# A change to a kernel

A Trainium2 kernel in Tile. Each change is traced through the code before it is run; then its result is given, and at the end why.

## The inputs

From the reference program:

~~~python
D_MODEL = 1024
BATCH = 1
SEQ = 512
DEPTH = 2
N_MIXERS = 2
N_POOL_LAYERS = (DEPTH + 1) // 2
N_ATTN_LAYERS = DEPTH // 2
ALPHA = (2.0 * DEPTH) ** 0.25
BETA = (8.0 * DEPTH) ** -0.25
LN_EPS = 1e-5
POOL_WINDOWS = (2, 4, 8, 16)
N_GROUPS = len(POOL_WINDOWS)
GROUP_W = D_MODEL // N_GROUPS
HEAD_DIM = 64
N_HEADS = D_MODEL // (2 * HEAD_DIM)
V_DIM = 2 * HEAD_DIM
D_ATTN = N_HEADS * V_DIM
Q_BLOCK = 128
NUM_BUCKETS = 32
MAX_EXACT = NUM_BUCKETS // 2
MAX_DISTANCE = 128
D_FF = ((int(math.ceil(8 * D_MODEL / 3)) + 255) // 256) * 256
kernel_name = "hybrid_pool_diffattn_deepnorm"
_drawn_inputs = setup_inputs
def setup_inputs(seed: int = 0) -> dict:
    key = jax.random.key(seed)
    ks = jax.random.split(key, 20)
    f32 = jnp.float32
    nrm = lambda k, s: jax.random.normal(k, s, f32)
    x = nrm(ks[0], (BATCH, SEQ, D_MODEL))
    pool_w = nrm(ks[1], (N_POOL_LAYERS, N_GROUPS, GROUP_W, GROUP_W)) * (GROUP_W ** -0.5) * BETA
    pool_scale = 1.0 + 0.02 * nrm(ks[2], (N_POOL_LAYERS, D_MODEL))
    w_qk = nrm(ks[3], (N_ATTN_LAYERS, D_MODEL, 2 * D_ATTN)) * (D_MODEL ** -0.5)
    w_v = nrm(ks[4], (N_ATTN_LAYERS, D_MODEL, D_ATTN)) * (D_MODEL ** -0.5) * BETA
    w_qkv = jnp.concatenate([w_qk, w_v], axis=-1)
    w_o = nrm(ks[5], (N_ATTN_LAYERS, D_ATTN, D_MODEL)) * (D_ATTN ** -0.5) * BETA
    lam_p = 0.1 * nrm(ks[6], (N_ATTN_LAYERS, 4, HEAD_DIM))
    subln_g = 1.0 + 0.02 * nrm(ks[7], (N_ATTN_LAYERS, V_DIM))
    rel_table = 0.5 * nrm(ks[8], (NUM_BUCKETS, N_HEADS))
    w_gate = nrm(ks[9], (DEPTH, D_MODEL, D_FF)) * (D_MODEL ** -0.5) * BETA
    w_up = nrm(ks[10], (DEPTH, D_MODEL, D_FF)) * (D_MODEL ** -0.5) * BETA
    w_down = nrm(ks[11], (DEPTH, D_FF, D_MODEL)) * (D_FF ** -0.5) * BETA
    ln_mix_g = 1.0 + 0.02 * nrm(ks[12], (DEPTH, D_MODEL))
    ln_mix_b = 0.02 * nrm(ks[13], (DEPTH, D_MODEL))
    ln_ffn_g = 1.0 + 0.02 * nrm(ks[14], (DEPTH, D_MODEL))
    ln_ffn_b = 0.02 * nrm(ks[15], (DEPTH, D_MODEL))
    return {"x": x, "pool_w": pool_w, "pool_scale": pool_scale, "w_qkv": w_qkv, "w_o": w_o,
            "lam_p": lam_p, "subln_g": subln_g, "rel_table": rel_table, "w_gate": w_gate,
            "w_up": w_up, "w_down": w_down, "ln_mix_g": ln_mix_g, "ln_mix_b": ln_mix_b,
            "ln_ffn_g": ln_ffn_g, "ln_ffn_b": ln_ffn_b}
def setup_inputs(seed=0):
    import zlib
    import numpy as np
    out = dict(_drawn_inputs(seed))
    spreads = {}
    factors = {'pool_scale': 8.0, 'subln_g': 8.0}
    for name, (base, spread) in spreads.items():
        noise = np.random.default_rng([zlib.crc32(name.encode()), seed]).standard_normal(out[name].shape)
        drawn = base * np.exp(spread * noise) if base else spread * noise
        out[name] = __import__('jax').numpy.asarray(drawn.astype(out[name].dtype))
    for name, factor in factors.items():
        out[name] = (out[name] * factor).astype(out[name].dtype)
    return out
~~~

## The kernel

This version passes the check below. Parts that the changes do not touch are left out, as marked.

~~~python
import math
from contextlib import ExitStack
import ml_dtypes
import numpy as np
import concourse.bass as bass
import concourse.tile as tile
from concourse import mybir
from concourse._compat import with_exitstack
from concourse.masks import make_identity
F32 = mybir.dt.float32
F32R = mybir.dt.float32r
BF16 = mybir.dt.bfloat16
# ... lines 13 to 15 left out
S = 512
# ... lines 17 to 20 left out
SB = S // P
FB = FF // P
HEADS = 8
# ... lines 24 to 41 left out
RAWS = 5
HALF = FB // 2
DOWN = ("P1", "Q5", "P6", "Q3", "P7", "P2", "Q4")
# ... lines 45 to 50 left out
ORDER = "f0 f1 f2 f3 p3 f4 p4 f5 p5 p6 p7 p8 p9 p10".split()
# ... lines 52 to 56 left out
AFFINE = {("P6", 2): (0, 1), ("P6", 3): (1, 1), ("Q3", 1): (2, 0), ("Q3", 2): (3, 0)}
GATE = ("P1", "Q5", "P6", "Q3", "P7", "P2", "Q4")
BEGUN = ("P6", "Q5", "P7", "Q3", "Q4")
BY_DMA = (0, 3, 4, 5)
PAIRS = [(0, 2), (2, 2), (4, 2), (6, 2), (8, 2), (10, 1)]
@with_exitstack
def trunk(ctx, tc, x, wall, pscale, lam_p, subln, table, lng, lnb, band, first, onehot, out):
    nc = tc.nc
    keep = ctx.enter_context(tc.tile_pool(name="keep", bufs=1))
    ps = ctx.enter_context(tc.tile_pool(name="ps", bufs=8, space=bass.MemoryType.PSUM))
    dram = ctx.enter_context(tc.tile_pool(name="dram", bufs=1, space=bass.MemoryType.DRAM))
    def bank(name):
        return ps.tile([P, 512], F32, tag="bank", name=name)
    xt = keep.tile([P, 2, 2, KB, 256], F32R, name="xt")
    def region(name):
        return keep.tile([P, 8192], F32R, tag="region", name=name)
    pooled = region("pooled").rearrange("p (i k t) -> p i k t", i=2, k=KB)
    ph, pl = pooled[:, 0], pooled[:, 1]
    def weight_pair(name):
        return tuple(
            keep.tile([P, 1024], F32R, tag=f"w{q}", name=f"{name}{q}", bufs=WBUFS) for q in "hl"
        )
    first_pair = weight_pair("pw0")
    res = keep.tile([P, SB, D], F32, name="res")
    def load_x(s):
        for d in range(2):
            c = slice(d * 512, (d + 1) * 512)
            nc.sync.dma_start(out=res[:, s, c], in_=x[s * P : (s + 1) * P, c])
    parts = {}
    raws = {}
    fetched = [0]
    divided = [0]
    attn = 2 + 3 * FB
    vrow = {c: attn + 2 * c for c in range(4)}
    qrow = attn + 8
    def rows_of_ffn(layer, c):
        g = list(range(c, c + 2 * EARLY[layer]))
        g += [c + 4 * k + i for k in PRE for i in (0, 3)]
        for kind, i in units(layer):
            g += [c + 2 * i + j for j in range(2)] if kind == "f" else [c + 4 * i + j for j in range(4)]
        return g + list(range(c + 2 * FB, c + 3 * FB))
    order_of_rows = (
        [vrow[0], vrow[0] + 1, vrow[3], vrow[3] + 1, qrow, qrow + 1, vrow[0], vrow[0] + 1]
        + [qrow + 2, qrow + 3, vrow[2], vrow[2] + 1]
        + list(range(qrow + 4, qrow + 2 * HEADS))
    )
    rows_of_wall = [0, 1] + rows_of_ffn(0, 2)
    attn = len(rows_of_wall)
    mixw = qrow + 2 * HEADS
    rows_of_wall += order_of_rows
    last_rows = len(rows_of_wall)
    rows_of_wall += [mixw + r for r in (4, 2, 3, 5, 6, 7)]
    rows_of_wall += rows_of_ffn(1, qrow + 3 * HEADS)
    total = len(rows_of_wall)
    added = {attn + 6 + r: vrow[1] + r for r in range(2)}
    added.update({last_rows + 1 + r: mixw + 6 + r for r in range(2)})
    by_dma = {attn + c for c in (9, *range(12, 24))}
    by_dma |= {last_rows + c for c in BY_DMA}
    def fetch(upto):
        while fetched[0] < min(upto, total):
            c = fetched[0]
            raws[c] = keep.tile([P, 1024], F32, tag="raw", name=f"raw{c}", bufs=RAWS)
            nc.sync.dma_start(out=raws[c], in_=wall[rows_of_wall[c]])
            if c in added:
                nc.gpsimd.dma_start(out=raws[c], in_=wall[added[c]], accum_op=ALU.add)
            fetched[0] += 1
    def split(dst_h, dst_l, src, scale=1.0, low=None):
        if scale != 1.0:
            nc.scalar.mul(dst_h, src, scale)
            nc.vector.scalar_tensor_tensor(
                dst_l, src, scale, dst_h.bitcast(F32), op0=ALU.mult, op1=ALU.subtract
            )
        else:
            nc.scalar.copy(dst_h, src)
            (low or nc.vector).tensor_tensor(dst_l, src, dst_h.bitcast(F32), op=ALU.subtract)
    def ready(upto, low=None):
        while divided[0] < min(upto, total):
            c = divided[0]
            fetch(c + RAWS)
            h, l = weight_pair(f"w{c}")
            raw = raws.pop(c)
            if c in by_dma:
                nc.scalar.copy(h, raw)
                nc.scalar.mul(l, raw, -1.0)
                nc.gpsimd.dma_start(
                    out=l, in_=wall[rows_of_wall[c]].bitcast(F32R), accum_op=ALU.add
                )
            else:
                split(h, l, raw, low=low)
            parts[c] = (h, l)
            divided[0] += 1
    def weights(c):
        ready(c + 1)
        return parts[c]
    def mm3(acc, a, b, start, stop):
        (ah, al), (bh, bl) = a, b
        nc.tensor.matmul(acc, ah, bh, start=start, stop=False)
        nc.tensor.matmul(acc, ah, bl, start=False, stop=False)
        nc.tensor.matmul(acc, al, bh, start=False, stop=stop)
    ident = keep.tile([P, P], F32, name="ident")
    make_identity(nc, ident)
    mhalf = keep.tile([P, 1], F32, name="mhalf")
    nc.gpsimd.memset(mhalf, -0.5)
    eps_t = keep.tile([P, 1], F32, name="eps_t")
    nc.gpsimd.memset(eps_t, EPS)
# ... lines 162 to 176 left out
    def residual(s, d, acc, scale=ALPHA):
        z = res[:, s, d * 512 : (d + 1) * 512]
        nc.vector.scalar_tensor_tensor(z, z, scale, acc, op0=ALU.mult, op1=ALU.add)
# ... lines 180 to 185 left out
    def spread_of(n, s):
        mv = keep.tile([P, 2], F32, tag="mv", name=f"mv{n}_{s}", bufs=2)
        nc.vector.bn_aggr(mv, stats.pop((n, s)))
        rs = keep.tile([P, 1], F32, tag="rs", name=f"rs{n}_{s}", bufs=2)
        nc.vector.tensor_scalar(rs, mv[:, 1:2], scalar1=EPS, scalar2=None, op0=ALU.add)
        nc.gpsimd.tensor_tensor(rs, rs, mhalf, op=ALU.pow)
        scales[n, s] = (mv, rs)
    def norm(n, s, done=None):
        if (n, s) not in scales:
            spread_of(n, s)
        mv, rs = scales.pop((n, s))
        z = res[:, s, :]
        if not done:
            nc.vector.tensor_scalar(
                z, z, scalar1=mv[:, 0:1], scalar2=rs, op0=ALU.subtract, op1=ALU.mult
# ... lines 201 to 203 left out
        halves = [slice(d * 512, (d + 1) * 512) for d in range(2)]
        for c in halves:
            nc.vector.scalar_tensor_tensor(
                z[:, c], z[:, c], mv[:, 0:1], gb[:, 0, c], op0=ALU.subtract, op1=ALU.mult
            )
        for c in halves:
            nc.vector.scalar_tensor_tensor(
                z[:, c], z[:, c], rs, gb[:, 1, c], op0=ALU.mult, op1=ALU.add
            )
            done(s, c)
    def affine(n, s, d=None):
# ... lines 215 to 217 left out
        nc.vector.tensor_tensor(z, z, gb[:, 0, c], op=ALU.mult)
        nc.vector.tensor_tensor(z, z, gb[:, 1, c], op=ALU.add)
    turns = {}
    def transposed(n, s):
        turns[n, s] = [bank(f"pt{n}_{s}_{i}") for i in range(2)]
        for kk in range(KB):
            nc.tensor.transpose(
                turns[n, s][kk // 4][:, kk % 4 * P : (kk % 4 + 1) * P],
                res[:, s, kk * P : (kk + 1) * P],
                ident,
            )
    def turned(n, s, kept=None):
        for i, pt in enumerate(turns.pop((n, s))):
# ... lines 231 to 244 left out
            split(*(xt[:, s // 2, j, 4 * i : 4 * i + 4, o : o + P] for j in range(2)), y)
    def turned_apart(n, s):
# ... lines 247 to 257 left out
        def in_full(i):
            for k in range(4):
                a, bias, scale = affine_of(i, k)
                nc.vector.tensor_scalar(
                    ys[i][:, k, :], a, scalar1=scale, scalar2=bias, op0=ALU.mult, op1=ALU.add
# ... lines 263 to 269 left out
        for i in (1, 0):
            nc.vector.tensor_tensor(ls[i], ys[i], hs[i].bitcast(F32), op=ALU.subtract)
# ... lines 272 to 278 left out
    def tall_step(step):
# ... lines 280 to 282 left out
        else:
            nc.gpsimd.dma_start(out=talls[0], in_=two_rows(step), accum_op=ALU.add)
    lines = dram.tile([HEADS, LINE], F32, name="lines")
    ctx.enter_context(tc.manual_schedule())
    with tc.tile_pool(name="pool", bufs=1) as pp:
# ... lines 288 to 291 left out
        nc.scalar.dma_start(out=d0, in_=first)
# ... lines 293 to 295 left out
        fetch(1)
        load_x(2)
        fetch(2)
        load_x(3)
        fetch(3)
# ... lines 301 to 314 left out
        xnh, xnl = (
            xt[:, i].rearrange("p a k s -> p (a k s)").rearrange("p (s d) -> p s d", s=SB)
            for i in range(2)
        )
        def split_x(s, d, low=None):
            c = slice(d * 512, (d + 1) * 512)
            split(xnh[:, s, c], xnl[:, s, c], res[:, s, c], low=low)
# ... lines 322 to 325 left out
        warm = bank("warm")
# ... lines 327 to 331 left out
        split(fh[:16, :, 0:16], fl[:16, :, 0:16], d0)
        split_x(0, 1)
        split(sch, scl, scrow)
# ... lines 335 to 338 left out
        def scale_weights(c):
            raw = raws[c]
            for j in range(2):
                r = raw[:, j * 512 : (j + 1) * 512].rearrange("p (k e) -> p k e", k=2)
                nc.vector.tensor_tensor(
# ... lines 344 to 346 left out
                    op=ALU.mult,
                )
        def pool_weights(c):
            h, l = weight_pair(f"pw{c}") if c else first_pair
            split(h, l, raws.pop(c))
# ... lines 352 to 356 left out
        made = {(0, g): bank(f"pool0_{g}") for g in range(4)}
        def spread():
            for c in range(2):
                scb.append(bank(f"sc{c}"))
# ... lines 361 to 383 left out
        def split_pooled(half, *groups):
            for g in groups:
                c = slice(half * 256, (half + 1) * 256)
                split(
# ... lines 388 to 392 left out
        def mixed(s, *ds):
            if s not in mixes:
                mixes[s] = [bank(f"mix{s}_{d}") for d in range(2)]
# ... lines 396 to 418 left out
        for g in range(4):
            made[1, g] = bank(f"pool1_{g}")
# ... lines 421 to 445 left out
        line = pp.tile([HEADS, LINE], F32, name="line")
        far = pp.tile([HEADS, 1], F32, name="far")
        nc.gpsimd.memset(line[:, NEAR:], 0.0)
        split(tbh, tbl, tb)
# ... lines 450 to 453 left out
        lines_bank = bank("lines")
# ... lines 455 to 483 left out
    def ffn(layer, late):
# ... lines 485 to 490 left out
        tt = nc.vector.tensor_tensor
        with tc.tile_pool(name=f"ffn{layer}", bufs=1) as fp:
# ... lines 493 to 505 left out
            def fetch_item(j):
                p, i = items[j]
                w = 512 * PAIRS[i][1]
                t = keep.tile([P, 1024], F32, tag="raw", name=f"r{layer}_{j}", bufs=RAWS)[:, :w]
                src = {"P1": 0, "P2": 2, "Q3": 3}
                if p in src:
                    nc.sync.dma_start(out=t, in_=block(i, src[p]))
                else:
                    m = {"Q5": 0, "P6": 3, "P7": 1, "Q4": 2}[p]
                    nc.sync.dma_start(out=t, in_=tsum[m, i, :, :w])
                drops[j] = t
            def refill():
                while held[0] < RAWS:
                    if fetched[0] < c1:
                        fetch(fetched[0] + 1)
# ... lines 521 to 544 left out
            def pair_chunks(k):
# ... lines 546 to 562 left out
                for w in order_of.split(", "):
# ... lines 564 to 576 left out
            halves = {j: parts[c0 + j] for j in range(divided[0] - c0)}
            finished = set(halves)
# ... lines 579 to 581 left out
            def advance(upto, strict=False):
                upto = min(upto, len(chunks))
                while not all(j in finished for j in range(upto)):
# ... lines 585 to 588 left out
                    if kind == "sum":
                        tt(t, raws[pair[0]], raws[pair[1]], op=ALU.add)
                    elif kind == "cast":
                        halves[j] = weight_pair(f"g{layer}_{j}")
                        nc.scalar.copy(halves[j][0], t)
                    else:
                        h, l = halves[j]
                        tt(l, t, h.bitcast(F32), op=ALU.subtract)
                        finished.add(j)
# ... lines 598 to 605 left out
            def product(acc, j, lo, hi, apart=None):
                h, l = halves[j]
                if apart:
                    for i, (w, e, ks) in enumerate(apart):
                        for k in ks:
                            nc.tensor.matmul(
                                wide(acc, lo, hi), (h, l)[w][:, k * P : (k + 1) * P],
                                x_at(k, lo, hi)[e], start=i == 0 and k == ks[0],
                                stop=i == len(apart) - 1 and k == ks[-1],
                            )
                    return
                for k in range(KB):
                    mm3(
                        wide(acc, lo, hi),
                        (h[:, k * P : (k + 1) * P], l[:, k * P : (k + 1) * P]),
                        x_at(k, lo, hi),
                        k == 0,
                        k == KB - 1,
                    )
            def gated(f, pg, pu):
                sg = keep.tile([P, S], F32, tag="y", name=f"sg{layer}_{f}", bufs=2)
                nc.scalar.activation(sg, pg, AF.Silu)
                tt(hid[:, f, :], sg, pu, op=ALU.mult)
# ... lines 629 to 633 left out
            def sums_of_x():
                r0, r1 = second_half
                r2, r3 = spare(5), spare(16)
                def whole(t, a, b):
                    tt(t, quarter(a, 0, b).bitcast(F32), quarter(a, 1, b).bitcast(F32), op=ALU.add)
                def high(m, t):
                    nc.scalar.copy(xs[:, m, 0], t)
                def low(m, t):
                    tt(xs[:, m, 1], t, xs[:, m, 0].bitcast(F32), op=ALU.subtract)
# ... lines 643 to 646 left out
                tt(r1, r0, r1, op=ALU.subtract)
                high(0, r1)
                tt(r0, r2, r0, op=ALU.subtract)
                high(2, r0)
                yield
                tt(r2, r1, r2, op=ALU.subtract)
# ... lines 653 to 655 left out
                tt(r3, r3, r2, op=ALU.add)
# ... lines 657 to 667 left out
            def load_terms(k):
# ... lines 669 to 681 left out
                nc.gpsimd.dma_start(out=t[:, 0], in_=src[:, :, 1], accum_op=ALU.add)
                terms[k] = t
            def sum_terms(k):
                t = terms.pop(k)
                tt(t[:, 1, 1], t[:, 0, 0], t[:, 1, 1], op=ALU.add)
                tt(t[:, 1, 0], t[:, 1, 1], t[:, 1, 0], op=ALU.add)
# ... lines 688 to 702 left out
            def sum_hidden(k):
                first, second = hid[:, k, :256], hid[:, k, 256:]
# ... lines 705 to 707 left out
                tt(u[:, 0, :], first, second, op=ALU.subtract)
                tt(second, second, a22, op=ALU.subtract)
                tt(u[:, 1, :], a12, first, op=ALU.subtract)
                tt(u[:, 1, :], u[:, 1, :], second, op=ALU.add)
# ... lines 712 to 714 left out
                tt(v[:, :, 1, :], u, v[:, :, 0, :].bitcast(F32), op=ALU.subtract)
# ... lines 716 to 721 left out
            def split_item(j):
                w = 512 * PAIRS[items[j][1]][1]
                h, l = (t[:, :w] for t in weight_pair(f"d{layer}_{j}"))
                split(h, l, drops.pop(j))
                made[j] = (h, l)
            def left(j):
# ... lines 728 to 731 left out
                if p in ("P7", "Q3"):
                    nc.gpsimd.dma_start(out=t.bitcast(F32), in_=ssum[:, 0 if p == "P7" else 1, :, r, :])
                else:
                    q = slice(r.start + HALF, r.stop + HALF)
                    src = {
                        "P1": hid[:, r, :256], "Q5": hid[:, r, 256:], "P6": hid[:, r, :256],
                        "P2": hid[:, q, :256], "Q4": hid[:, q, 256:],
                    }[p]
                    if p == "P6":
                        tt(src, hid[:, r, 256:], src, op=ALU.subtract)
                    split(t[:, 0], t[:, 1], src)
# ... lines 743 to 752 left out
            accs = [(bank(f"g{layer}_{f}"), bank(f"u{layer}_{f}")) for f in range(early)]
# ... lines 754 to 758 left out
            def half_product(acc, j, left, start, stop, high_first=False):
                h, l = halves[j]
# ... lines 761 to 775 left out
            lefts = {
                "P1": [quarter(0, i, 0) for i in range(2)],
                "P2": [quarter(0, i, 1) for i in range(2)],
                "Q4": [quarter(1, i, 1) for i in range(2)],
            }
            for m, p in enumerate(("Q5", "P6", "P7", "Q3")):
# ... lines 782 to 796 left out
            for lo in (0, 256):
                for f in range(early):
                    for i in range(2):
# ... lines 800 to 804 left out
                        product(accs[f][i], number[f, i], lo, lo + 256, way)
# ... lines 806 to 817 left out
                if not lo:
                    for k in PRE:
                        pre_a[k], b = bank(f"A{layer}_{k}"), bank(f"B{layer}_{k}")
# ... lines 821 to 825 left out
                        half_product(b, number[k, 5, "pair"], lefts["P2"], True, True, True)
                        turn_late()
                        tt(g, both(b), g, op=ALU.add)
                        next(sums)
                    bankB = b
            def plain(f):
                k = f // 2
                j = number[f, 0]
                a = (bank(f"g{layer}_{f}"), bank(f"u{layer}_{f}"))
                for i in range(2):
                    product(a[i], j + i, 0, S, by_part if f == i == 0 else None)
# ... lines 837 to 841 left out
                if f < SB:
# ... lines 843 to 849 left out
            def strassen(k):
                names = {"P1": "A", "P6": "A", "P7": "A", "Q4": "A", "Q5": "C", "Q3": "C", "P2": "B"}
                begun = k in PRE
                banks = {"A": pre_a[k] if begun else bank(f"A{layer}_{k}"), "C": bank(f"C{layer}_{k}")}
                banks["B"] = bankB
                rows = hid[:, k : k + HALF + 1 : HALF, :]
                first, second = rows[:, :, :256], rows[:, :, 256:]
                def tile_of(i):
                    return keep.tile([P, S], F32, tag="y", name=f"sg{layer}_{k}_{i}", bufs=2)
                for p in BEGUN if begun else GATE:
                    acc = banks[names[p]]
                    j = number[k, GATE.index(p), "pair"]
                    half_product(
                        acc, j, lefts[p], p in ("P1", "Q5"), p in ("Q4", "Q3", "P2")
# ... lines 864 to 867 left out
                    elif p == "Q5":
                        nc.scalar.copy(second, acc)
                    elif p == "P6":
                        nc.scalar.copy(first, acc)
                    elif p == "Q3":
# ... lines 873 to 875 left out
                        tt(first, acc, first, op=ALU.subtract)
                    elif p == "P7":
                        tt(second, second, acc, op=ALU.subtract)
                    elif p == "P2":
# ... lines 880 to 885 left out
                    if p == "Q3":
                        behind.extend(sum_hidden(i) for i in SPARED if SPARED[i] == k)
                    if p == "P2":
                        nc.scalar.activation(both(g0), acc, AF.Silu)
                    elif p == "Q4":
                        tt(first, both(g0), first, op=ALU.mult)
                        tt(second, both(g1), second, op=ALU.mult)
# ... lines 893 to 903 left out
            def add_to(s, d, acc, scale=1.0, op=ALU.add):
                z = res[:, s, d * 512 : (d + 1) * 512]
                nc.vector.scalar_tensor_tensor(z, z, scale, acc, op0=ALU.mult, op1=op)
            def multiply(j, accs, which):
                p, i = items[j]
                wh, wl, h, l = made[j]
                first = p in ("P1", "Q5", "P2") and i == 0
                last = i == len(PAIRS) - 1
                m = PAIRS[i][1]
                for s in which:
                    for k in range(m):
                        r = slice(s * P, (s + 1) * P)
                        c = slice(k * 512, (k + 1) * 512)
                        for e, (x, y) in enumerate(((h, wh), (h, wl), (l, wh))):
                            nc.tensor.matmul(
                                accs[s], x[:, k, r], y[:, c],
                                start=first and k == 0 and e == 0,
                                stop=last and k == m - 1 and e == 2,
# ... lines 922 to 926 left out
            for p in DOWN:
                j0 = DOWN.index(p) * len(PAIRS)
                if p in ("P2", "Q4") and not final:
                    tall_step(0 if p == "P2" else 1)
                if p in ("P1", "Q5", "P2"):
                    banks[p] = [bank(f"{p}_{layer}_{s}") for s in range(2)]
                accs = banks[{"P1": "P1", "Q5": "Q5", "Q3": "Q5", "P2": "P2"}.get(p, "P1")]
                together = len(PAIRS) - (tail if p == "Q4" else 0)
                for i in range(together):
                    j = j0 + i
                    prepare(j + 5, j + 4)
                    if p == "Q4":
# ... lines 939 to 946 left out
                    if (p, i) == ("Q4", 2) and not final:
                        tall_step(2)
                    multiply(j, accs, range(2))
                    if (p, i) == ("Q5", 1):
# ... lines 951 to 955 left out
                for s in range(2):
                    if p == "P1":
                        add_to(s, 0, accs[s], ALPHA)
                    elif p == "Q5":
                        add_to(2 + s, 1, accs[s], ALPHA)
                    elif p == "P6":
                        add_to(s, 1, accs[s], ALPHA, op=ALU.subtract)
                    elif p == "Q3":
                        add_to(s, 1, accs[s])
                        stat(n, s, 1)
                    elif p == "P7":
                        add_to(2 + s, 1, accs[s], op=ALU.subtract)
                        stat(n, 2 + s, 1)
                    elif p == "P2":
                        add_to(s, 0, accs[s])
                        stat(n, s, 0)
                    elif p == "Q4":
# ... lines 973 to 994 left out
    def attention():
        n = 2
        with tc.tile_pool(name="attn", bufs=1) as ap:
# ... lines 998 to 1007 left out
            vals = ap.tile([P, SB, D], F32, name="vals")
# ... lines 1009 to 1011 left out
            nc.gpsimd.dma_start(out=short, in_=two_rows(2), accum_op=ALU.add)
# ... lines 1013 to 1019 left out
            def scalars():
                lj = ap.tile([P, HD], F32, name="lj")
                le = ap.tile([P, 2], F32, name="le")
                for i in range(2):
                    nc.vector.tensor_tensor_reduce(
                        out=lj, in0=lp[:, 2 * i, :], in1=lp[:, 2 * i + 1, :], op0=ALU.mult,
                        op1=ALU.add, scale=1.0, scalar=0.0, accum_out=le[:, i : i + 1],
# ... lines 1027 to 1029 left out
                nc.vector.tensor_scalar(
                    nlam, le[:, 1:2], scalar1=le[:, 0:1], scalar2=-LAMBDA_INIT,
                    op0=ALU.subtract, op1=ALU.add,
                )
                nc.vector.tensor_scalar(
                    gcol, gcol, scalar1=1.0 - LAMBDA_INIT, scalar2=None, op0=ALU.mult
# ... lines 1036 to 1039 left out
            lefts = {
                "P1": xt[:, 0, :, :4], "P2": xt[:, 0, :, 4:], "Q4": xt[:, 1, :, 4:],
                "P6": sums[:, 0], "Q5": sums[:, 1], "Q3": sums[:, 2], "P7": sums[:, 3],
            }
            slots = {h: whole[:, h] for h in range(HEADS)}
# ... lines 1045 to 1049 left out
            def sum_at(p, lo, hi):
                if p in ("Q5", "P7"):
                    return columns(lo, 0 if p == "Q5" else 2, hi - lo)
                if p == "P6":
# ... lines 1054 to 1057 left out
            places = {"Q5": (0, 0), "P6": (0, 1), "P7": (1, 0), "Q3": (1, 1)}
# ... lines 1059 to 1063 left out
            vs, qk, soft, outs, mid, biases, maps = {}, {}, {}, {}, {}, {}, {}
            def values(p, r, accs, w):
                wh, wl = w
                xh, xl = (lefts[p][:, i] for i in range(2))
                for s in range(2):
                    t = slice(s * P, (s + 1) * P)
                    for q in range(2):
                        kk = 2 * r + q
                        c = slice(q * 512, (q + 1) * 512)
                        for e, (a, b) in enumerate(((xh, wh), (xh, wl), (xl, wh))):
                            nc.tensor.matmul(
                                accs[s], a[:, kk, t], b[:, c],
                                start=p in ("P1", "Q5", "P2") and kk + e == 0,
                                stop=p in ("Q4", "Q3", "P2") and (kk, e) == (3, 2),
# ... lines 1078 to 1081 left out
            def split_values(h):
                vh = ap.tile([P, SB, P], F32R, tag="vh", name=f"vh{h}")
                vl = ap.tile([P, SB, P], F32R, tag="vl", name=f"vl{h}")
                split(vh, vl, vals[:, :, h * P : (h + 1) * P])
# ... lines 1086 to 1096 left out
            def split_query(h, nm, acc):
# ... lines 1098 to 1102 left out
                else:
                    hh, ll = (slots[6 if nm == "q" else 7][:, i, :] for i in range(2))
                split(hh, ll, acc, -(HD**-0.5) if nm == "q" else 1.0)
# ... lines 1106 to 1124 left out
            def scores(h, *qs):
                (qh, ql), (kh, kl) = qk[h, "q"], qk[h, "k"]
                accs = [bank(f"s{h}_{qs[0]}_{c}") for c in range(2)]
                outs = {}
                for n, q in enumerate(qs):
                    wide = max((q + 1) * P, 256)
                    outs[q] = [acc[:, 256 * n : 256 * n + wide] for acc in accs]
                for i, (a, b) in enumerate(((qh, kh), (ql, kh), (qh, kl))):
                    for q in qs:
                        for c in range(2):
                            r = slice(c * HD, (c + 1) * HD)
                            nc.tensor.matmul(
                                outs[q][c], a[r, q * P : (q + 1) * P],
                                b[r, : outs[q][c].shape[-1]],
# ... lines 1139 to 1141 left out
                for q in qs:
                    maps[h, q] = [o[:, : (q + 1) * P] for o in outs[q]]
            def softmax(h, q):
# ... lines 1145 to 1147 left out
                for c in range(2):
                    p = soft[h][c][:, OFF[q] : OFF[q] + w]
                    nc.vector.tensor_tensor_reduce(
                        out=p, in0=accs[c], in1=biases[h][:, w - 1 :: -1] if w < S else biases[h][:, ::-1],
                        op0=ALU.add, op1=ALU.min, scale=1.0, scalar=3.0e38,
# ... lines 1153 to 1158 left out
            def combine(h, q):
# ... lines 1160 to 1163 left out
                nc.vector.tensor_scalar(
                    p1[:, r], p1[:, r], scalar1=sm[:, q, 1:2], scalar2=nlam,
                    op0=ALU.mult, op1=ALU.mult,
                )
                nc.vector.scalar_tensor_tensor(
                    p0[:, r], p0[:, r], sm[:, q, 0:1], p1[:, r], op0=ALU.mult, op1=ALU.add
                )
            def transposed(h):
                a = soft.pop(h)[0]
                for nb, ks in enumerate(((0,), (3, 1), (2,))):
                    pt = bank(f"at{h}_{nb}")
                    o = 0
                    for k in ks:
                        for q in range(k, SB):
                            nc.tensor.transpose(
                                pt[:, o : o + P],
                                a[:, OFF[q] + k * P : OFF[q] + (k + 1) * P],
                                ident,
                            )
                            o += P
                    at = AOFF[ks[0]] + (P if ks[0] == 3 else 0)
                    split(ah[:, at : at + o], al[:, at : at + o], pt[:, :o])
            def mix(h):
                vh, vl = vs.pop(h)
                acc = bank(f"o{h}")
                for k in range(SB):
                    w0 = max((SB - k) * P, 256)
                    mm3(
# ... lines 1192 to 1195 left out
                        k == SB - 1,
# ... lines 1197 to 1201 left out
                split(sh, sl, sq, low=nc.gpsimd if h < HEADS - 1 else None)
                outs[h] = (acc, sh, sl)
            def root(h):
                acc, sh, sl = outs[h]
                ss = bank(f"ss{h}")
                nc.tensor.matmul(ss, ones, sh, start=True, stop=False)
                nc.tensor.matmul(ss, ones, sl, start=False, stop=True)
                rs = ap.tile([P, S], F32, tag="rso", name=f"rso{h}")
                nc.scalar.activation(rs, ss, AF.Ln, bias=eps_t, scale=1.0 / (2 * HD))
                nc.scalar.activation(rs, rs, AF.Exp, scale=-0.5)
                outs[h] = (acc, rs)
            def two(t):
                return t.rearrange("p (a t) -> p a t", a=2)
            def scaled(h):
                acc, rs = outs[h]
                tt = nc.vector.tensor_tensor
                nc.vector.scalar_tensor_tensor(rs, acc, gcol, rs, op0=ALU.mult, op1=ALU.mult)
                first, second = (rs[:, 256 * a : 256 * a + 256] for a in range(2))
                def halves(t):
                    return t.rearrange("p (a t) -> p a t", a=2)
                if h < 4:
                    nc.scalar.copy(comps[:, 0, h], first)
                    nc.scalar.copy(sum_at("Q5", h, h + 1)[:, 0], halves(second))
# ... lines 1225 to 1240 stand in the diff
                    whole[:, 4:6, i, :256].bitcast(F32).rearrange("p h (a t) -> p h a t", a=2)
                    for i in range(2)
                )
                nc.vector.tensor_tensor(t, a, b, op=ALU.add)
                nc.vector.tensor_tensor(t, t, sum_at("P6", 0, 2), op=ALU.add)
            def split_sum(p, lo, hi):
                a, b = places[p]
                h, l = (
                    xt[:, a, i, 4 * b + lo : 4 * b + hi].rearrange("p h (a t) -> p h a t", a=2)
                    for i in range(2)
                )
                split(h, l, sum_at(p, lo, hi))
            def left_of(p, j, e, t):
                r = slice(t * P, (t + 1) * P)
                if p == "P1":
                    return comps[:, e, j, r]
                if p in places:
                    a, b = places[p]
                    return xt[:, a, e, 4 * b + j, r]
                if p == "Q4":
                    r = slice(256 + t * P, 256 + (t + 1) * P)
                return slots[4 + j][:, e, r]
            wsum, wparts, apart = [], {}, {}
            def sum_step(step):
                if not wsum:
                    wsum.append(keep.tile([P, 2, D], F32, tag="gb", name="wsum"))
                if step in (0, 2):
                    r = mixw + step
                    nc.sync.dma_start(
                        out=wsum[0], in_=wall[r : r + 2].rearrange("r p t -> p r t")
                    )
                    return
                r = mixw + (2 if step == 1 else 6)
                for i in range(2):
                    nc.gpsimd.dma_start(out=wsum[0][:, i], in_=wall[r + i], accum_op=ALU.add)
            def sum_weights(p, i, low=None):
                h, l = weight_pair(f"o{p}{i}")
                split(h, l, wsum[0][:, i], low=low)
                wparts[p, i] = (h, l)
            def sum_cast(p, i):
                wparts[p, i] = weight_pair(f"o{p}{i}")
                nc.scalar.copy(wparts[p, i][0], wsum[0][:, i])
            def sum_low(p, i, engine=None):
                h, l = wparts[p, i]
                (engine or nc.vector).tensor_tensor(
                    l, wsum[0][:, i], h.bitcast(F32), op=ALU.subtract
                )
            def begin_apart():
                for i in range(2):
                    r = last_rows + 1 + i
                    fetch(r + 1)
                    apart[i] = raws.pop(r)
                    nc.gpsimd.dma_start(out=apart[i], in_=wall[mixw + i], accum_op=ALU.add)
            def apart_weights(p, i, low=None):
                h, l = weight_pair(f"o{p}{i}")
                split(h, l, apart[i], low=low)
                wparts[p, i] = (h, l)
                if p == "P6":
                    nc.gpsimd.dma_start(out=apart[i], in_=wall[mixw + 4 + i], accum_op=ALU.add)
            def row_weights(p, i):
                c = where[0]
                wparts[p, i] = weights(c)
                where[0] += 1
                if c == last_rows:
                    divided[0] += 2
                    where[0] += 2
            def product(p, js, accs, ts=(0, 1), by_term=False):
                todo = [(e, t, j) for t in ts for j in js for e in range(3)]
                if by_term:
                    todo.sort(key=lambda x: x[0])
                for e, t, j in todo:
                    w = wparts[p, j // 2][e == 1]
                    nc.tensor.matmul(
                        accs[t], left_of(p, j, e // 2, t), w[:, j % 2 * 512 : j % 2 * 512 + 512],
                        start=p in ("P1", "Q5", "P2") and (j, e) == (0, 0),
                        stop=p in ("Q4", "Q3", "P2") and (j, e) == (3, 2),
                        skip_group_check=True,
                    )
            def read(s, d, acc, scale=1.0, op=ALU.add):
                z = res[:, s, d * 512 : (d + 1) * 512]
                nc.vector.scalar_tensor_tensor(z, z, scale, acc, op0=ALU.mult, op1=op)
            def whole_x(t, a, b):
                nc.vector.tensor_tensor(
                    t, xt[:, a, 0, 4 * b : 4 * b + 4].bitcast(F32),
                    xt[:, a, 1, 4 * b : 4 * b + 4].bitcast(F32), op=ALU.add,
                )
            def high(m, t):
                nc.scalar.copy(sums[:, m, 0], t)
            def low(m, t):
                nc.vector.tensor_tensor(
                    sums[:, m, 1], t, sums[:, m, 0].bitcast(F32), op=ALU.subtract
# ... lines 1332 to 1334 left out
            def pair_of(name, raw):
                h, l = weight_pair(name)
                split(h, l, raw)
# ... lines 1338 to 1340 left out
            va = [bank(f"va{s}") for s in range(2)]
# ... lines 1342 to 1348 left out
            vb = [bank(f"vb{s}") for s in range(2)]
            w = take(2)
            for r in range(2):
                values("P2", r, vb, w[r])
# ... lines 1353 to 1355 left out
            combined(r1, r0, r1, ALU.subtract)
            combined(r0, r2, r0, ALU.subtract)
            combined(r2, r1, r2, ALU.subtract)
            accs = [bank(f"{nm}0") for nm in "qk"]
# ... lines 1360 to 1368 left out
            nc.gpsimd.dma_start(out=tall, in_=two_rows(3), accum_op=ALU.add)
            for s in range(2):
                combined(part(0, 0, s), va[s], part(0, 0, s), ALU.add)
# ... lines 1372 to 1374 left out
            for r in range(2):
                values("P6", r, va, wide6[r])
# ... lines 1377 to 1379 left out
            combined(r3, r3, r2, ALU.add)
# ... lines 1381 to 1387 left out
                nc.scalar.copy(part(1, 1, s), va[s])
            low(2, r3)
            load_gb(1)
            ready(where[0] + 2)
            for r in range(2):
                values("Q4", r, va, wide4[r])
            vc = [bank(f"vc{s}") for s in range(2)]
            w = take(2)
            for s in range(2):
                nc.scalar.copy(part(1, 0, s), va[s])
            ready(where[0] + 2)
            for r in range(2):
                values("Q5", r, vc, w[r])
            ah, al = (ap.tile([P, AW], F32R, tag=t, name=t) for t in ("ah", "al"))
            for t in (ah, al):
                nc.gpsimd.memset(t[:, :P].bitcast(F32), 0.0)
            last = HEADS - 1
            for h in range(HEADS):
                if h > 0:
                    combine(h - 1, 3)
                if h > 0:
                    split_values(h - 1)
                if h == 0:
# ... lines 1411 to 1418 stand in the diff
                    begin_apart()
                if h > 0:
                    accs = [bank(f"{nm}{h}") for nm in "qk"]
                    w = take(2)
                    if h < last:
                        ready(where[0] + {1: 3}.get(h, 1))
                    else:
                        for i in range(2):
                            sum_weights("P1", i)
                        sum_step(1)
                        row_weights("P2", 0)
                    query(accs[0], w[0])
                    split_query(h, "q", accs[0])
                    if h > 1:
                        root(h - 2)
                    query(accs[1], w[1])
                    if h < last:
                        ready(where[0] + {1: 4}.get(h, 2))
                    if h > 1:
                        scaled(h - 2)
                    split_query(h, "k", accs[1])
                    if h == 1:
                        w = take(2)
                        for r in range(2):
                            values("Q3", r, vc, w[r])
                        for s in range(2):
                            combined(part(0, 1, s), vc[s], part(0, 1, s), ALU.subtract)
# ... lines 1446 to 1451 stand in the diff
                    softmax(h, q)
                if h == 0:
                    for s in range(2):
                        combined(part(1, 1, s), vc[s], part(1, 1, s), ALU.subtract)
                for q in (2, 3):
                    scores(h, q)
                if h == last:
                    sum_cast("Q5", 0)
                combine(h, 0)
                if h > 0:
                    mix(h - 1)
                softmax(h, 2)
                combine(h, 1)
                softmax(h, 3)
                combine(h, 2)
            c = [bank(f"woc{t}") for t in range(2)]
            product("P1", (0, 1), c)
            combine(last, 3)
# ... lines 1470 to 1504 stand in the diff
            sum_step(3)
            early_sums()
            split_sum("Q3", 0, 2)
            split_sum("Q3", 2, 4)
            for t in range(2):
                read(2 + t, 1, d[t], ALPHA)
            for t in range(2):
                read(t, 1, c[t], ALPHA, ALU.subtract)
            split_sum("P7", 0, 4)
            for t in range(2):
                read(t, 0, e[t])
                stat(n, t, 0)
            for t in range(2):
                product("Q3", range(4), d, (t,))
                read(t, 1, d[t])
                stat(n, t, 1)
                spread_of(n, t)
                norm(n, t)
            for i in range(2):
                sum_weights("P7", i)
            load_gb(n)
            product("P7", range(4), c)
            turn(n, 0)
            for i in range(2):
                apart_weights("Q4", i)
            for t in range(2):
                read(2 + t, 1, c[t], op=ALU.subtract)
                stat(n, 2 + t, 1)
            for t in range(2):
                product("Q4", range(4), c, (t,))
# ... lines 1535 to 1553 left out
def constants():
# ... lines 1555 to 1557 left out
    first = np.zeros((16, 4, 16), np.float32)
    for g, w in enumerate(WINDOWS):
# ... lines 1560 to 1563 left out
        first[:, g] = np.where((r >= 0) & (r < w), np.float32(1.0) / cnt, 0) - (r == 0)
# ... lines 1565 to 1568 left out
    return band.astype(ml_dtypes.bfloat16), first, onehot
def layout(w):
# ... lines 1571 to 1576 left out
    def ffn(layer):
        g = cols(w["w_gate"][layer], P)
        u = cols(w["w_up"][layer], P)
        for k in range(HALF):
            f = [k, k + HALF]
            if k in SPLIT:
                halves = [m[f][:, :, h : h + 4] for m, h in ((g, 0), (u, 0), (u, 4), (g, 4))]
                pieces.append(np.stack(halves).transpose(0, 2, 1, 3, 4).reshape(4, P, 1024))
# ... lines 1585 to 1606 left out
def kernel(**inputs):
# ... lines 1608 to 1610 left out
    band, first, onehot = constants()
    arrays = {
# ... lines 1613 to 1625 left out
        "in_first": first,
# ... lines 1627 to 1640 left out
~~~

## The check

Each version is built for the chip and then run in the instruction-level simulator with its race detector on. The run must end, and the outputs must be finite and agree with the reference within bounds. A version can fail by a data race, a semaphore race, a deadlock, NaN or inf, wrong values, a read of memory that it has not written, or a refusal by the build. The simulator fills memory that was never written with NaN and refuses most reads of bytes that still belong to an earlier tile. Tile gives a tile its slot at its first write; tiles of one tag take their slots in the order in which the code first writes them, while other ready work may be reordered; a deadlock over slots is found when the kernel is built.

## Change 1, to the kernel above

~~~diff
--- before.py
+++ after.py
@@ -1225,16 +1225,26 @@
                     tt(sum_at("P7", h, h + 1)[:, 0], halves(first), halves(second), op=ALU.subtract)
                     tt(comps[:, 1, h], first, comps[:, 0, h].bitcast(F32), op=ALU.subtract)
                     return
+                if h < last - 1:
+                    sums_of(h)
+                    late_split(h)
+            def sums_of(h):
+                rs = outs[h][1]
+                tt = nc.vector.tensor_tensor
+                first, second = (
+                    rs[:, 256 * a : 256 * a + 256].rearrange("p (a t) -> p a t", a=2)
+                    for a in range(2)
+                )
                 j = h - 4
                 s1, s2, s4, s3 = (sum_at(p, j, j + 1)[:, 0] for p in ("Q5", "P6", "Q3", "P7"))
-                tt(s1, s1, halves(second), op=ALU.subtract)
+                tt(s1, s1, second, op=ALU.subtract)
                 nc.vector.scalar_tensor_tensor(
-                    s2, s3, -1.0, halves(second), op0=ALU.mult, op1=ALU.subtract
-                )
-                if h < last:
-                    split(slots[h][:, 0], slots[h][:, 1], rs)
+                    s2, s3, -1.0, second, op0=ALU.mult, op1=ALU.subtract
+                )
                 if j > 1:
-                    tt(s4, halves(first), s2, op=ALU.add)
+                    tt(s4, first, s2, op=ALU.add)
+            def late_split(h):
+                split(slots[h][:, 0], slots[h][:, 1], outs[h][1])
             def early_sums():
                 t = sum_at("Q3", 0, 2)
                 a, b = (
@@ -1411,8 +1421,6 @@
                     scalars()
                 if 1 < h <= SB + 1:
                     affine(n - 1, h - 2)
-                if h == SB + 2:
-                    sum_step(0)
                 if h + 1 < HEADS:
                     load_bias(h + 1)
                 if h == last:
@@ -1446,6 +1454,8 @@
                     transposed(h - 1)
                 if h == last:
                     apart_weights("P6", 0, nc.gpsimd)
+                if h == SB + 2:
+                    sum_step(0)
                 start_scores(h)
                 scores(h, 0, 1)
                 for q in range(2):
@@ -1470,35 +1480,39 @@
             sum_low("Q5", 0)
             split_values(last)
             root(last - 1)
+            scaled(last - 1)
+            split_sum("Q5", 0, 2)
             row_weights("P2", 1)
-            split_sum("Q5", 0, 2)
             product("P1", (2, 3), c)
+            e = [bank(f"woe{t}") for t in range(2)]
+            product("P2", (0, 1), e)
+            transposed(last)
+            sum_cast("Q5", 1)
+            sum_low("Q5", 1, nc.gpsimd)
+            sums_of(last - 1)
             for t in range(2):
                 read(t, 0, c[t], ALPHA)
-            e = [bank(f"woe{t}") for t in range(2)]
-            product("P2", (0, 1), e)
-            scaled(last - 1)
-            sum_weights("Q5", 1)
-            sum_step(2)
-            transposed(last)
+            split_sum("P6", 0, 2)
+            apart_weights("P6", 1, nc.gpsimd)
+            late_split(last - 1)
             d = [bank(f"wod{t}") for t in range(2)]
             product("Q5", (0, 1), d)
-            split_sum("P6", 0, 2)
             mix(last)
-            apart_weights("P6", 1)
             product("P6", (0, 1), c)
             root(last)
             split_sum("Q5", 2, 3)
             split_sum("P6", 2, 3)
-            for i in range(2):
-                row_weights("Q3", i)
             product("Q5", (2,), d)
+            product("P6", (2,), c)
             product("P2", (2,), e)
-            product("P6", (2,), c)
+            row_weights("Q3", 0)
             scaled(last)
+            sums_of(last)
             split_sum("Q5", 3, 4)
             split_sum("P6", 3, 4)
-            split(slots[last][:, 0], slots[last][:, 1], outs[last][1])
+            late_split(last)
+            row_weights("Q3", 1)
+            sum_step(2)
             product("Q5", (3,), d, by_term=True)
             product("P6", (3,), c, by_term=True)
             product("P2", (3,), e, by_term=True)
~~~

### Trace

1. The hunks in order.
 - Hunk 1: `scaled(h)` for h >= 4 is cut into `scaled` (the `rs` product; for h < last-1 also `sums_of` and `late_split`), `sums_of(h)` (writes `sum_at` Q5, P6, Q3) and `late_split(h)` (writes `slots[h]`). Heads 6 and 7 call the last two by hand.
 - Hunk 2: `sum_step(0)` leaves its place at the top of the trip h == SB+2 = 6.
 - Hunk 3: `sum_step(0)` returns in the same trip, before `start_scores(h)`. It touches `wsum`, tag "gb".
 - Hunk 4: the tail is reordered: `scaled(last-1)` earlier, `sum_weights("Q5", 1)` becomes `sum_cast` plus `sum_low(..., nc.gpsimd)`, `apart_weights("P6", 1, nc.gpsimd)` moves up, `row_weights("Q3", i)` are spread out, `sum_step(2)` moves after the second one. Tags: "hl" weight pairs, "bank", "rso", "gb", raw slots.

2. Names in hunk 1. `sums_of` and `late_split` are defined in `attention()` after `scaled`, but `scaled` is called only in the loop, so the closures are bound by then. `last` is assigned before the loop (`last = HEADS - 1`). `halves` was local to `scaled` and is still used there by the h < 4 branch. In `sums_of`, `first` and `second` are rearranged `[P, 2, 128]`, the shape `halves(...)` gave. `outs[h][1]` is `rs` because `root` sets `outs[h] = (acc, rs)` and `scaled` writes that tile in place. Names and shapes agree.

3. Coverage per head. Old: `if h < last` did the split, so heads 4, 5, 6; head 7 was split by hand. New: h < 6 runs both for 4 and 5; head 6 has `sums_of(last - 1)` and `late_split(last - 1)`; head 7 has `sums_of(last)` and `late_split(last)`. No head is missed or doubled. The old order put the split before the Q3 sum for j = 2; the two write different places unless `slots` aliases `sum_at`.

4. Does `slots[h]` overlap the sums? `slots = {h: whole[:, h] for h in range(HEADS)}`, and `early_sums` reads `whole[:, 4:6, i, :256]`. So slots 4..7 hold heads 4..7 in h and l. The query split uses `slots[6 if nm == "q" else 7][:, i, :]` in the else branch: slots 6 and 7 carry some head's q and k. Which head is at omitted lines 1098 to 1102. `late_split(last-1)` writes slot 6 after the loop, after `scores(last, ...)`; in the old code `scaled(last-1)` was after the loop too, so the write is still after every score. Tile orders the write behind the matmul reads.

5. `sum_at` for P7 is `columns(lo, 2, ...)`, Q5 `columns(lo, 0, ...)`. Values: head 6 has j = 2. s1 = s1 - second; s2 = -s3 - second; s4 = first + s2. The s3 read is the P7 sum written by head 2. Formulas are unchanged.

6. Is the Q5 sum split before it is complete? In the new tail, `scaled(last - 1)` is followed by `split_sum("Q5", 0, 2)`, columns j = 0, 1, which come from heads 4 and 5. `scaled(h-2)` in the loop handles head 4 at h = 6 and head 5 at h = 7, so both are ready, through `sums_of` inside. `split_sum("P6", 0, 2)` also needs j 0, 1: ready. `split_sum("Q5", 2, 3)` and P6 2..3 need head 6: `sums_of(last - 1)` comes before `read(t, 0, c[t], ALPHA)`, hence before. `split_sum(..., 3, 4)` follow `sums_of(last)`. Closed.

7. Who else reads the old contents? `split_sum("Q5", 0, 2)` writes `xt[:, 0, i, 0:2]`, with P1's left as `comps` and P2's as `slots[4 + j]`. Places Q5 (0,0), P6 (0,1), P7 (1,0), Q3 (1,1) lie in xt; `xt` as queries' input was last used by `query(accs[1], w[1])` at h = 7, before. P2 (0, 1) reads slots 4 and 5, written by heads 4, 5. `product("P2", (2,), e)` reads slot 6: `late_split(last - 1)` precedes `d = ...`. `product("P2", (3,), e, ...)` reads slot 7 after `late_split(last)`. Closed.

8. Could the P6 sum in `early_sums` be affected? It does `t = sum_at("Q3", 0, 2)`, reading slots 4 and 5 and `sum_at("P6", 0, 2)`; it is after `sum_step(3)`, with P6 already split into xt but the float sum intact. Unchanged in order.

9. The "rso" tag. `rs = ap.tile([P, S], F32, tag="rso", ...)` in a pool with bufs=1. `root(last - 1)` takes the slot; readers are `scaled(last-1)`, `sums_of(last-1)`, `late_split(last-1)`. The next first write is in `root(last)`, which comes after `late_split(last - 1)` and `mix(last)`. All reads of rso6 precede it. Question: rso5 before `root(last-1)`: head 5's `scaled` at h = 7 does both uses inline. And `root(last)` follows with `scaled`, `sums_of`, `late_split` all before anything else takes the slot. Closed.

10. The "bank" tag, bufs=8. Takes after the loop: c (2), `root(last-1)` ss, e (2), transposed(last) 3 in turn, d (2), mix o7, root ss7. Old order of first writes: c, ss6, e, at7 (3), d, o7, ss7. New: c, ss6, e, at7, d, o7, ss7. The same sequence. Holders: o6 is released by `scaled(last-1)`, which used to follow the P2 (0,1) product and now precedes it; earlier release only. At `transposed(last)`: c2, e2, plus three at-banks = 7; each at-bank is copied by its own split. d2 then reuses. Live at mix: c, e, d, o7 = 7, ss7 = 8. Fits eight.

11. c is accumulated by P1, read with `read(t, 0, c[t], ALPHA)` and continues with P6 (`start` false). The read follows `product("P1", (2, 3), c)` and precedes `product("P6", (0, 1), c)`. In the new text the read stands after `sums_of(last - 1)` and still before P6. Same-bank accesses are ordered by Tile. Closed.

12. The wsum contents. `sum_step(0)` loads rows mixw+0, +1 (P1). Then step 1 accumulates +2, +3, giving Q5 after `sum_weights("P1", i)` in h = 7. `sum_cast("Q5", 0)` in the loop, `sum_low("Q5", 0)` after, then Q5 1 cast and low. `sum_step(2)` reloads rows mixw+2,+3 into the same tile: it must follow `sum_low("Q5", 1, nc.gpsimd)`. New: it follows by far. `sum_step(3)` accumulates rows +6, +7 for P7, after. Closed by Tile's WAR tracking on `wsum`.

13. The "gb" tag and hunk 3. `wsum` is allocated at first call and first written by the load. At h = 6 the old place was the top, after `affine(n - 1, h - 2)`, whose h condition is h <= 5. So gb for n-1 is last read at h = 5. Nothing printed between the two places touches "gb"; h = 6 is below `last`. First reader is `sum_weights("P1", i)` at h = 7. Next `load_gb(n)` stays after `sum_weights("P7", i)`. Closed.

14. Weight pairs, tags "wh"/"wl" with WBUFS slots (value omitted). First-write order, old: P2_1 (rows), Q5_1, P6_1, Q3_0, Q3_1. New: P2_1, Q5_1, P6_1, Q3_0, Q3_1. The order is unchanged. Question: can a slot wait on a reader written later? Releases: pair P1 after `product("P1", (2,3))`, old and new the same. Q3_0's write came before `product("Q5", (2,), d)` and now after; later only. Q5_1 is cast after P2 (0,1), as before. P6_1 moved before `product("Q5", (0, 1), d)`. Live at P6_1's write: Q5_0, Q5_1, P2_0, P2_1, P6_0, P6_1 = 6, P1's two being finished. Old at the Q3 writes, before the Q5 finish: these 6 plus Q3's two = 8 with nothing released, since Q5, P6 and P2 all had products to come. So WBUFS is at least 8 unless the old would deadlock; new peak is the same 8 at Q3_1. Closed.

15. Raws. `apart_weights("P6", 1, nc.gpsimd)` reads `apart[1]`, then accumulates mixw+5; `apart_weights("P6", 0, ...)` already did so in the loop. `apart` P6 comes from `begin_apart` with its two rows added. The later reader is Q4. Closed. `row_weights("Q3", i)` calls `weights(c)`, in the same order; `where` for P2_0 does c == last_rows and skips 2. `ready` fetches `c + RAWS`, capped at `total`, so moving later only delays FFN prefetch; five raw slots, two kept by apart, as before. Rows past last_rows+5 would be FFN raws whose fetch in ready(Q3_1) comes in the same sequence.

16. Do dram fetches deadlock through slot order? The raw tag's first writes stay in the row sequence, and apart slots free at the Q4 reads, much later in both. Fetch for c = last_rows+5 asks upto +10; five raw slots with two held gives waits that a DMA on the sync queue meets. `sum_step(2)` is a `nc.sync.dma_start` and now sits after the fetches of `row_weights("Q3", 1)` on that queue, where before it preceded both Q3 rows. Does it stand behind a fetch that needs `apart`'s release, whose Q4 split is after `sum_weights("P7")`, which needs `sum_step(2)`?

17. Counts. Let L = last_rows. ready at c calls `fetch(c + 5)`, so fetched becomes c+5, rows to c+4. For c = L+5 (Q3_1): rows up to L+9. Raw slots: rows L+1 and L+2 are apart; P2_1 is L+3, Q3 L+4, L+5. With rotating slots, row L+6 reuses L+1's slot and L+7 L+2's. Already P2_1 (c = L+3) issues rows to L+7. `apart` is freed only at `apart_weights("Q4", i)`. In strict rotation row L+6 would wait for the Q4 split. It is issued in `ready(L+3)`, so in the old order too, before old `sum_step(2)`. Since old `row_weights("P2", 1)` precedes old `sum_step(2)`, the blockage would have existed there if rotation were strict; with slots from a free pool it does not arise: the Q3 sequence needs L+3, L+4, L+5 only, already in flight.

18. With a free pool: live slots apart 2, others 3. At P2_1, L+6 and L+7 need freed slots: L+0 (freed at P2_0) and L+3 itself. Before the split of L+3, fetch wants L+7: held are L+1, L+2, L+3, L+4, L+5 = 5, so L+6 waits for L+3's split and L+7 for L+4's, i.e. Q3_0's. On the sync queue old `sum_step(2)` then stood behind L+7, waiting on Q3_0's copy, which came after but did not need wsum. New: at Q3_1, rows to L+9 are issued: L+6 takes L+3's, L+7 L+4's, L+8 L+5's, L+9 needs L+6's release, or an apart's. L+6 is an FFN weight, released by FFN `ready`. `sum_step(2)` now stands behind L+8 and L+9. L+9's slot comes from `apart_weights("Q4", 0)`, after `product("P7", range(4), c)`, which needs `sum_weights("P7")`, which needs `sum_step(2)`.

19. Cap and variant check. `fetch` stops only at `total`, and the FFN rows `rows_of_ffn(1, ...)` follow, many. L+5 are five rows after L: `rows_of_wall += [mixw + r for r in (4, 2, 3, 5, 6, 7)]` gives L..L+5; row L is mixw+4 (P2_0), L+1, L+2 the aparts, L+3 = mixw+5 (P2_1), L+4, L+5 = mixw+6, +7 (Q3). So the count holds. In the old order, `sum_step(2)` stood before both Q3 rows, behind L+7 only, and L+8, L+9 blocked nothing it needed. Here the sync queue holds L+9 waiting for a raw slot while the load that frees it stands behind it. `manual_schedule()` keeps queue order as written.

20. The remaining access: gpsimd operands in `sum_low` are SBUF (`wsum`, pairs), legal. The weighing: values, banks, rso and wsum all close; the raw slots form a cycle: the fetch of L+9 waits for `apart` (or L+6), that waits for Q4 or FFN, these wait for `sum_weights("P7")`, which waits for `sum_step(2)` behind L+9 on the sync queue. The forecast is a deadlock, found when the kernel is built.

Verdict before the run: it deadlocks (chance of passing: 14 in 100).

### Result

The version deadlocked.

~~~text
DeadlockException: Deadlock detected!
Tile raw105_5896 (needed by I-5897, InstDMACopy from kernel.py::119) is waiting for a slot of tag 'raw' of pool 'keep' (bufs=5); all of that tag's slots are held by raw102_5734, raw103_5736, raw104_5879, raw97_5202, raw98_5326.
If the tiles on a line above must be live at the same time, raise bufs= for their tag or give some of them another tag.
  line 1651, in kernel: with tile.TileContext(nc) as tc:
~~~

## Trying a fix

Steps 16 to 19 found this cycle. With `last_rows` = 96, raw105 is L+9, raw97 and raw98 are the two `apart` tiles, and raw102 to raw104 are later FFN rows. Moving `sum_step(2)` behind `row_weights("Q3", 1)` set it off; it must precede that call's fetch.

~~~diff
--- before.py
+++ after.py
@@ -1512,6 +1512,6 @@
             split_sum("P6", 3, 4)
             late_split(last)
+            sum_step(2)
             row_weights("Q3", 1)
-            sum_step(2)
             product("Q5", (3,), d, by_term=True)
             product("P6", (3,), c, by_term=True)
~~~

`sum_step(2)` now stands behind L+8 only, whose slot comes from splitting L+5 in `row_weights("Q3", 1)`, and that split needs no `wsum`. L+9 may then wait for `apart_weights("Q4", i)`, as before the change. The load still follows both `sum_low` reads. No tile or slot is added. The remaining risk is a later fault that the deadlock hid, in the reordered banks or weight pairs, which step through cleanly. Chance of passing: 88 in 100.

The patched version passed the check.

The pass confirms the cycle's link: moving one call frees the build, though the patched version was not run on a chip. The patch cures the fault and gives up only the load's place after the last Q3 row; L+9 still waits for an `apart` slot. The try's "it must precede that call's fetch" is too strict: a fetch that stops short of L+9 would break the cycle too. Hunks were not tested singly.

## Why change 1 failed

The rule, from the code and the runs: under `manual_schedule()`, a prefetch may wait for a slot that a long-lived tile holds only if nothing which that tile's release needs stands behind the prefetch on the same queue. In the kernel before the change, `sum_step(2)` preceded both Q3 rows, so the last prefetch could wait for `apart_weights("Q4", i)` while the reload of `wsum` went ahead. That order alone protected these lines, for `fetch(c + RAWS)` made the same count there.

On a chip. The build stops while the instructions are being ordered, so no program exists and nothing reaches a chip.

The trace in hindsight. Steps 16 to 19 decided it.

Step 2 is false at "only in the loop": `scaled(last - 1)` and `scaled(last)` stand after the loop, where the closures are bound all the same.

Step 14 is false at "8 with nothing released": `wparts[p, j // 2]` ends each pair 0 with product (0, 1), so the old Q3 writes made 5 live pairs, Q3's two included, and "WBUFS is at least 8" does not follow. The new P6_1 write also makes 5, itself included, not 6.

Step 15 is false at "only delays FFN prefetch": the fetch also moved ahead of `sum_step(2)`.

Step 18 is false at "L+0 (freed at P2_0)" for L+6 or L+7: L+5 takes that slot, as its next sentence implies.

Step 19's `manual_schedule()` queue order was a guess, which both runs support: the patched version changes nothing but that order. Step 17's free-pool doubt is settled by the message: raw102 (L+6) holds a slot while raw97 and raw98 still hold theirs, so the slots do not rotate.

To carry over. When a load is moved behind a prefetching call on the same DMA queue, count the slots that long-lived tiles of the prefetch's tag hold, and check whether any prefetched tile waits for a release that needs the moved load.
